# A change to a kernel

A Trainium2 kernel in raw Bass. Each change is traced through the code before it is run; then its result is given, and at the end why.

## The inputs

From the reference program:

~~~python
D_MODEL = 1024
BATCH = 1
SEQ = 512
DEPTH = 2
MEM_LEN = 256
EPS = 1e-6
NEG_INF = -1e30
FORCE_SCORE = 1e4
POOL_WIDTH = D_MODEL // 2
POOL_WINDOWS = (2, 4, 8, 16)
POOL_GROUPS = len(POOL_WINDOWS)
POOL_GROUP_DIM = POOL_WIDTH // POOL_GROUPS
DN_WIDTH = D_MODEL - POOL_WIDTH
DN_HEAD_DIM = 128
DN_HEADS = DN_WIDTH // DN_HEAD_DIM
DN_CONV = 4
DN_CHUNK = 64
A_SIZES = (POOL_WIDTH, DN_WIDTH, DN_WIDTH, DN_WIDTH, DN_WIDTH, DN_HEADS, DN_HEADS)
IN_A_COLS = POOL_WIDTH + 4 * DN_WIDTH + 2 * DN_HEADS
NSA_HEAD_DIM = 64
NSA_HEADS = D_MODEL // NSA_HEAD_DIM
NSA_GROUPS = 4
NSA_REP = NSA_HEADS // NSA_GROUPS
NSA_KV = NSA_GROUPS * NSA_HEAD_DIM
CMP_LEN = 32
CMP_STRIDE = 16
CMP_HIDDEN = 2 * NSA_HEAD_DIM
SLC_LEN = 64
SLC_TOP = 16
WINDOW = 512
NSA_QBLOCK = 32
C_SIZES = (D_MODEL, NSA_KV, NSA_KV, NSA_KV, NSA_KV, NSA_KV, NSA_KV, 3 * NSA_HEADS)
IN_C_COLS = D_MODEL + 6 * NSA_KV + 3 * NSA_HEADS
XA_HEADS = 4
XA_HEAD_DIM = D_MODEL // XA_HEADS
FF_DIM = 4 * D_MODEL
def setup_inputs(seed=0):
    out = dict(first_inputs(seed))
    for name, value in second_inputs(seed + 1).items():
        if name != "x":
            out[name + "_2"] = value
    return out
def setup_inputs(seed=0):
    import zlib
    import numpy as np
    out = dict(_drawn_inputs(seed))
    spreads = {}
    factors = {'c_pe_k': 8.0,
     'xa_ln': 8.0,
     'xa_mem_ln': 4.777,
     'a_q_gain_2': 8.0,
     'a_k_gain_2': 8.0,
     'a_sinks_2': 8.0,
     'b_conv_b_2': 8.0,
     'c_gamma_2': 8.0}
    for name, (base, spread) in spreads.items():
        noise = np.random.default_rng([zlib.crc32(name.encode()), seed]).standard_normal(out[name].shape)
        drawn = base * np.exp(spread * noise) if base else spread * noise
        out[name] = jnp.asarray(drawn.astype(out[name].dtype))
    for name, factor in factors.items():
        out[name] = (out[name] * factor).astype(out[name].dtype)
    return out
~~~

## The kernel

This version passes the check below. Parts that the changes do not touch are left out, as marked.

~~~python
from contextlib import ExitStack
import concourse.bass as bass
from concourse import mybir
F32 = mybir.dt.float32
U32 = mybir.dt.uint32
ALU = mybir.AluOpType
ACT = mybir.ActivationFunctionType
AX = mybir.AxisListType
P = 128
D = 1024
KB = D // P
T1 = 512
# ... lines 13 to 18 left out
NT2 = (T2 + P - 1) // P
# ... lines 20 to 29 left out
LIN = {}
# ... lines 31 to 33 left out
    LIN[_n] = dict(tiles=_tiles, ks=_ks, T=_T, tile0=_tile, unit0=_unit, units=_units)
# ... lines 35 to 37 left out
def evacuated(name):
    return 2 + LIN[name]["unit0"] + LIN[name]["units"]
# ... lines 40 to 47 left out
CONST_AT = {}
# ... lines 49 to 58 left out
PARAM_AT = {}
# ... lines 60 to 64 left out
NARROW = {"beta": (0, 4), "alpha": (4, 4), "nsa_gate": (8, 48), "ig": (56, 8), "fg": (64, 8)}
# ... lines 66 to 68 left out
NORM = {}
def _norm(name, per, groups):
    global _b, _g
    before = list(NORM.values())[-1]["group0"] if NORM else 0
    NORM[name] = dict(per=per, groups=groups, block0=_b, group0=_g, index=len(NORM), before=before)
# ... lines 74 to 78 left out
for _l in range(2):
    if _l:
        _norm("c", 8, 1)
    _norm(f"mem{_l}", 8, 1)
    _norm(f"xa{_l}", 8, 1)
    _norm(f"ff{_l}", 8, 1)
_norm("final", 8, 1)
_norm("A0", 8, 1)
_norm("A0_qk", 1, 10)
_norm("B", 8, 1)
_norm("B_h", 2, 8)
_norm("C", 8, 1)
# ... lines 91 to 96 stand in the diff
    return NORM[name]["index"] + 1
def spread_before(name):
    return sum(N["groups"] for N in NORM.values() if N["groups"] > 1 and N["index"] < NORM[name]["index"])
def pieces(t0):
    h = T2 // 2
    return [(c, max(t0, c * h), (c + 1) * h) for c in range(2) if max(t0, c * h) < (c + 1) * h]
def pair(view, T):
    return view if T <= 512 else view.rearrange("p (c t) -> p c t", c=2)
def build(nc, x_in, mem_in, meta_in, w_tiles, w_narrow, w_cmp, consts, pick_halves, params, out, stop=None):
    ctx = ExitStack()
    with ctx:
        def sb(name, shape, dt=F32):
            return ctx.enter_context(nc.sbuf_tensor(name, shape, dt))
        def sem(name):
            return ctx.enter_context(nc.semaphore(name))
        resid = sb("resid", [P, KB, T2])
        xn = sb("xn", [P, KB * T2])
        ring = [sb(f"ring{j}", [P, KB, NTW]) for j in range(2)]
        Z = sb("Z", [P, 32 * T2])
        AUX = sb("AUX", [P, 20 * T2])
        SCR = sb("SCR", [P, 12 * T2])
# ... lines 118 to 121 left out
        PL = ctx.enter_context(nc.psum_tensor("PL", [P, 4, 512], F32))
        PX = ctx.enter_context(nc.psum_tensor("PX", [P, 4, 512], F32))
        def K(name, a=0, b=None):
            at, w = CONST_AT[name]
            return cst[:, at + a:at + (w if b is None else b)]
        def K2(name, width):
            at = CONST_AT[name][0]
            return cst[:, at:at + width]
        def Q(name, a=0, b=None):
            at, w = PARAM_AT[name]
            return par[:, at + a:at + (w if b is None else b)]
        def blocks(buf, T, at=0, n=None):
            n = (buf.shape[1] // T - at) if n is None else n
            return buf[:, at * T:(at + n) * T].rearrange("p (b t) -> p b t", t=T)
        Z1, Z2 = blocks(Z, T1, 0, 32), blocks(Z, T2, 0, 32)
        X1, X2 = blocks(xn, T1, 0, 8), blocks(xn, T2, 0, 8)
        A1, A2 = blocks(AUX, T1, 0, 20), blocks(AUX, T2, 0, 20)
        S1, S2 = blocks(SCR, T1, 0, 12), blocks(SCR, T2, 0, 12)
# ... lines 140 to 145 stand in the diff
        ring_in = [sem("ring_in0"), sem("ring_in1")]
        lin_done = sem("lin_done")
        psum_free = sem("psum_free")
        ff_hid = sem("ff_hid")
        gate_done = sem("gate_done")
        norm_sq = sem("norm_sq")
# ... lines 152 to 157 stand in the diff
        act_step = sem("act_step")
        t_ps = sem("t_ps")
        t_sb = sem("t_sb")
        mile = sem("mile")
        amile = sem("amile")
        pick_in = sem("pick_in")
        pads = sem("pads")
# ... lines 165 to 172 left out
        o_done = sem("o_done")
# ... lines 174 to 184 left out
        hg_kt, hg_ktsb, hg_o, hg_osb, hg_ds, hg_st = (
            sem(n) for n in ("hg_kt", "hg_ktsb", "hg_o", "hg_osb", "hg_ds", "hg_st"))
# ... lines 187 to 190 left out
        N_S, N_BANK = 4, 3
# ... lines 192 to 256 left out
        vpad_a = Z[:, 20 * T2:20 * T2 + 3840].rearrange("p (k g c) -> p k g c", k=5, g=4)
# ... lines 258 to 279 left out
        JOBS, job0, group0 = {}, {}, {}
# ... lines 281 to 318 left out
        pick64 = AUX[0:20, 0:1280]
# ... lines 320 to 327 left out
        ML_USES = ["row", "row", "piece"]
# ... lines 329 to 332 left out
        def ml_bank(n, kind="row"):
            at = [i for i, k in enumerate(ML_USES) if k == kind][n - 1]
            return PX[:, at % 2, :]
        def last_of_half(j, c):
            return j == max(J for J, C, _a, _e in ML_PIECES if C == c)
        AC = AUX[:, 0:8 * T2].rearrange("p (h t) -> p h t", h=8)
# ... lines 339 to 347 left out
        def psb(Pt, b, T):
            return Pt[:, b, 0:T] if T <= 512 else Pt[:, b:b + 2, 0:T // 2]
        def halves(T):
            return [(0, 0, T)] if T <= 512 else [(0, 0, T // 2), (1, T // 2, T)]
        def norm_spec(name):
            L = lambda n, i, w=8: [Q(n, w * i + b, w * i + b + 1) for b in range(w)]
            r1b, r2b = [res1[:, b, :] for b in range(8)], [resid[:, b, :] for b in range(8)]
            x1b, x2b = [X1[:, b, :] for b in range(8)], [X2[:, b, :] for b in range(8)]
            if name == "a":
                return r1b, x1b, L("a_ln", 0), 1.0 / D, T1
# ... lines 358 to 364 stand in the diff
            if name == "final":
                return r1b, r1b, L("final_ln", 0), 1.0 / D, T1
            if name in ("A0", "B", "C", "A1"):
                return r2b, x2b, L("norm_gain", ("A0", "B", "C", "A1").index(name)), 1.0 / D, T2
            if name == "dn_qk":
                bl = [A1[:, b, :] for b in range(8)]
                return bl, bl, [float(P) ** -0.5] * 4 + [1.0] * 4, 1.0, T1
            if name == "dn_o":
                bl = [A1[:, 4 + b, :] for b in range(4)]
                return bl, bl, [Q("o_norm")] * 4, 1.0 / P, T1
            if name in ("A0_qk", "A1_qk"):
                i = int(name[1])
                bl = [Z2[:, b, :] for b in range(10)]
                return bl, bl, [Q("q_gain", i, i + 1)] * 8 + [Q("k_gain", i, i + 1)] * 2, 1.0 / 64, T2
            if name == "B_h":
                bl = [Z2[:, 16 + b, :] for b in range(16)]
                return bl, bl, L("b_h_gain", 0, 16), 1.0 / 256, T2
            if name == "C_o":
                bl = [Z2[:, b, :] for b in range(8)]
                return bl, bl, L("c_o_gain", 0), 1.0 / P, T2
        def evac(name):
            if name in ("a_in", "c_in"):
                return "copy", Z1[:, 0:20, :]
            if name in ("a_out", "c_out", "xo0", "xo1", "f20", "f21"):
                return "add", res1
            if name[:2] == "xk":
                return "copy", xk
            if name[:2] == "xv":
                return "copy", xv
            if name[:2] == "xq":
                return "copy", Z1[:, 0:8, :]
            if name[:2] == "f1":
                return "relu2", Z1
            if name in ("A0_in", "A1_in"):
                return "copy", Z2[:, 0:12, :]
            if name in ("B_in", "C_in"):
                return "copy", Z2
            if name in ("A0_z", "A1_z"):
                return "gate", Z2[:, 12:20, :]
            if name in ("B_og", "B_z"):
                return "gate", Z2[:, 16:32, :]
            if name == "C_z":
                return "gate", Z2[:, 0:8, :]
            return "add", resid
        def lin_src(name):
            T = LIN[name]["T"]
            if name[:2] in ("xk", "xv"):
# ... lines 412 to 417 stand in the diff
                return Z2[:, 12:20, :]
            if name == "B_out":
                return Z2[:, 16:32, :]
            if name == "C_out":
                return Z2[:, 0:8, :]
            return X2
        LAYERS = ["delta", "mem0", "ff0", "nsa", "mem1", "ff1", "final", "win0", "mlstm", "hgrn", "win1"]
        if stop is not None:
            LAYERS = LAYERS[:LAYERS.index(stop) + 1]
        LAST_LIN = {"delta": "a_out", "mem0": "xo0", "ff0": "f20", "nsa": "c_out", "mem1": "xo1", "ff1": "f21",
                    "final": "f21", "win0": "A0_out", "mlstm": "B_out", "hgrn": "C_out", "win1": "A1_out"}
        last_tile = LIN[LAST_LIN[LAYERS[-1]]]["tile0"] + LIN[LAST_LIN[LAYERS[-1]]]["tiles"]
        def layer_done(k):
# ... lines 431 to 436 stand in the diff
            def load(n, j):
                sp.dma_start(ring[j][:], w_tiles[bass.ds(n, 1)].rearrange("a p (k n) -> (a p) k n", k=KB)
                             ).then_inc(ring_in[j], 16)
            load(0, 0)
            load(1, 1)
            with sp.Fori(1, last_tile // 2) as i:
                for j in range(2):
                    sp.wait_ge(lin_done, 4 * i + 2 * j - 2)
                    load(2 * i + j, j)
            s, v = layer_done(len(LAYERS) - 1)
# ... lines 447 to 450 left out
        def _(pe):
            nt = [0]
            def t_step():
# ... lines 454 to 457 left out
                return PX[:, n % 4, :]
            def norm(name, ready=()):
                src, dst, gain, inv, T = norm_spec(name)
                N = NORM[name]
                G = N["groups"]
                at = 2 * (N["index"] % 2)
# ... lines 464 to 469 stand in the diff
                if name in ("A0_qk", "A1_qk"):
                    rows, lhs, pick = 2 * G, lambda b: K("sum_row64", 18 - 2 * b, 38 - 2 * b), pick64
                elif G > 1:
                    rows, lhs, pick = G, lambda b: K("sum_row", 7 - b // N["per"], 7 - b // N["per"] + G), K("pick")
                for b in range(n_blocks):
                    bb = N["block0"] + b
                    pe.wait_ge(norm_sq, bb + 1)
                    for c, a, e in halves(T):
                        mm = pe.matmul(PX[0:rows, at + c, 0:e - a], lhs(b), sq_buf[:, bb % 4, a:e],
                                       start=b == 0, stop=b == n_blocks - 1)
                    mm.then_inc(norm_sq_used, 1)
                if G == 1:
                    return
                pe.wait_ge(norm_rows, rooted(name))
                if name in ("A0_qk", "A1_qk"):
                    pe.wait_ge(pick_in, 16 * (int(name[1]) + 1))
                for g in range(G):
                    if g >= 2:
                        pe.wait_ge(norm_done, N["group0"] + g - 1)
                    for c, a, e in halves(T):
                        mm = pe.matmul(PX[:, 2 * (g % 2) + c, 0:e - a], pick[0:rows, P * g:P * g + P],
                                       std_buf[0:rows, N["index"] % 2, a:e], start=True, stop=True)
                    mm.then_inc(norm_bc, 1)
            def linear(name, ready):
                L = LIN[name]
                T, ks = L["T"], L["ks"]
                src = lin_src(name)
                for s, v in ready:
                    pe.wait_ge(s, v)
                step = max(2, ks)
                with pe.Fori(0, L["tiles"] // step) as i:
                    for t in range(step):
                        kc = t % ks
                        pe.wait_ge(ring_in[t % 2], (L["tile0"] // 2 + t // 2 + 1) * 16 + i * (8 * step))
                        for h in range(2):
                            if kc == 0:
                                pe.wait_ge(psum_free, L["unit0"] + 2 * (t // ks) + h + 1 + i * (2 * step // ks))
                            for k in range(KB):
                                for c, a, e in halves(T):
                                    mm = pe.matmul(PL[:, 2 * h + c, 0:e - a], ring[t % 2][:, k, P * h:P * h + P],
                                                   src[:, KB * kc + k, a:e],
                                                   start=kc == 0 and k == 0, stop=kc == ks - 1 and k == KB - 1)
                            mm.then_inc(lin_done, 1)
            def attention(name):
# ... lines 514 to 533 left out
                def values(n):
# ... lines 535 to 537 left out
                    if job["first"] and G >= 2:
                        pe.wait_ge(o_done, G - 1)
# ... lines 540 to 555 left out
            def delta():
                norm("a")
                linear("a_in", [(norm_done, normed("a"))])
                for name in ("beta", "alpha"):
                    at, w = NARROW[name]
# ... lines 561 to 569 left out
                pe.wait_ge(norm_done, normed("dn_qk"))
# ... lines 571 to 652 left out
            def memory(l, before):
                norm(f"mem{l}")
                linear(f"xk{l}", [(norm_done, normed(f"mem{l}"))])
                linear(f"xv{l}", [])
                norm(f"xa{l}")
                linear(f"xq{l}", [(norm_done, normed(f"xa{l}"))])
                pe.wait_ge(norm_std, rooted(f"xa{l}"))
                pe.wait_ge(psum_free, evacuated(f"xq{l}"))
# ... lines 661 to 666 left out
                attention(f"mem{l}")
                linear(f"xo{l}", [(o_done, group0[f"mem{l}"] + 16)])
            def feed_forward(l):
                norm(f"ff{l}")
                linear(f"f1{l}", [(norm_done, normed(f"ff{l}"))])
                linear(f"f2{l}", [(ff_hid, 32 * (l + 1))])
            def nsa():
                norm("c")
# ... lines 675 to 680 stand in the diff
                pe.wait_ge(psum_free, evacuated("c_in"))
                for blk in (8, 9, 10, 11):
                    ps = t_step()
                    pe.matmul(ps, K("half_swap"), Z1[:, blk, :], start=True, stop=True).then_inc(t_ps, 1)
                pe.wait_ge(t_sb, nt[0])
                pe.wait_ge(cmp_in, 16)
                for x in range(2):
# ... lines 688 to 702 left out
                for blk in (12, 16):
                    for b in range(2):
                        ps = t_step()
                        pe.matmul(ps, K("half_swap"), Z1[:, blk + b, :], start=True, stop=True).then_inc(t_ps, 1)
# ... lines 707 to 718 left out
            def window(i):
                n = f"A{i}"
                norm(n)
                linear(n + "_in", [(norm_done, normed(n))])
                pe.wait_ge(psum_free, evacuated(n + "_in"))
                norm(n + "_qk")
                pe.wait_ge(norm_done, normed(n + "_qk"))
                for b in range(10):
# ... lines 727 to 729 left out
                    for c, a, e in halves(T2):
                        mm = pe.matmul(PX[:, 2 * (r % 2) + c, 0:e - a], K("rope_swap"), Z2[:, b, a:e], start=True, stop=True)
                    mm.then_inc(rope_ps, 1)
                pe.wait_ge(rope_sb, 10 * i + 10)
                for j in range(NT2):
                    w = min(P, T2 - P * j)
                    ps = t_step()
                    for b in range(2):
                        mm = pe.transpose(ps[0:w, P * b:P * b + P], Z2[:, 10 + b, P * j:P * j + w], ident)
                    mm.then_inc(t_ps, 1)
                for b in range(2):
                    for c, a, e in halves(T2):
# ... lines 742 to 753 stand in the diff
                        ps = t_step()
                        for k in range(KB):
                            mm = pe.matmul(ps[0:w, 0:e - a], nar[:, k, at:at + w], X2[:, k, a:e], start=k == 0, stop=k == KB - 1)
                        mm.then_inc(t_ps, 1)
                pe.wait_ge(psum_free, evacuated("B_in"))
                for j in range(NT2):
# ... lines 760 to 767 left out
                for j in range(NT2):
# ... lines 769 to 829 left out
            def hgrn():
                norm("C")
                linear("C_in", [(norm_done, normed("C"))])
                pe.wait_ge(norm_std, rooted("C"))
                pe.wait_ge(psum_free, evacuated("C_in"))
# ... lines 835 to 868 left out
                def output(h, c):
# ... lines 870 to 873 left out
                    m = NT2 * h + c
                    if m >= 2:
                        pe.wait_ge(hg_osb, m - 1)
                    o = PL[:, 1 + 2 * (m % 2), 0:w]
                    pe.wait_ge(hg_st, (NT2 - 1) * h + c) if m else None
# ... lines 879 to 882 left out
                    if c < NT2 - 1:
                        pe.matmul(PL[:, 2, 0:P], kTt[h % 2][:, c, :], vt_c[:, c, P * h:P * h + P],
                                  start=True, stop=True).then_inc(hg_ds, 1)
                for h in range(8):
                    for v in range(NL):
                        level(h, v)
                        if v == 3:
                            keys_turned(h)
                        if h and 2 <= v < 2 + NT2:
                            output(h - 1, v - 2)
                for c in range(NT2):
# ... lines 894 to 900 stand in the diff
                if layer == "delta":
                    delta()
                elif layer in ("mem0", "mem1"):
                    memory(int(layer[3]), k)
                elif layer in ("ff0", "ff1"):
                    feed_forward(int(layer[2]))
                elif layer == "nsa":
                    nsa()
                elif layer == "final":
                    norm("final")
                elif layer in ("win0", "win1"):
                    window(int(layer[3]))
                elif layer == "mlstm":
                    mlstm()
                else:
                    hgrn()
        @block.scalar
        def _(act):
# ... lines 919 to 921 left out
                ins.then_inc(act_step, 1)
                act.wait_ge(act_step, own[0])
            nt = [0]
            am = [0]
            def t_step():
                n = nt[0]
# ... lines 928 to 943 stand in the diff
                act.activation(pair(std_buf[0:rows, N["index"] % 2, 0:T], T), psb(PX[0:rows], 2 * (N["index"] % 2), T),
                               ACT.Sqrt, scale=inv, bias=K("eps", 0, 1)[0:rows]).then_inc(norm_std, 1)
            def gate(name, func):
                L = LIN[name]
                T = L["T"]
                with act.Fori(0, L["tiles"] // 2) as i:
                    for r in range(4):
                        act.wait_ge(lin_done, 2 * L["tile0"] + r + 1 + i * 4)
                        act.wait_ge(gate_done, GATE0[name] + r - 1 + i * 4)
                        act.activation(pair(gate_tmp[:, r % 2, 0:T], T), psb(PL, 2 * (r % 2), T), func).then_inc(psum_free, 1)
            def attention(name):
                jobs, J0 = JOBS[name], job0[name]
                def exps(n):
# ... lines 957 to 959 left out
                    if job["sink"] is not None:
                        act.activation(es[b][0:nq], Q("sinks", job["sink"], job["sink"] + 1)[0:nq], ACT.Exp,
                                       bias=nm[b][0:nq])
                    if job["tab"] is not None:
                        src, scale = Sbuf[b], -1.0
                    else:
                        src, scale = sc_bank[J % N_BANK], job["scale"]
# ... lines 967 to 991 left out
            def delta(ready):
                norm("a", ready)
                for b in range(12):
                    act.wait_ge(conv_done, b + 1)
                    act.activation(A1[:, b, :], A1[:, b, :], ACT.Silu).then_inc(conv_act, 1)
# ... lines 997 to 1017 left out
                for dst in (ktm, vtm):
                    for c in range(4):
                        ps = t_step()
                        act.activation(dst[:, c], ps.rearrange("p (h d) -> p h d", h=4), ACT.Copy).then_inc(t_sb, 1)
# ... lines 1022 to 1026 left out
                for n in range(len(LEVELS) * 4):
# ... lines 1028 to 1030 left out
                    act.activation(Yb[n % 2], PX[:, n % 2, :].rearrange("p (h d) -> p h d", h=4), ACT.Copy).then_inc(dn_y, 1)
                for c in range(4):
# ... lines 1033 to 1035 left out
                    act.activation(VN, PX[:, 1, :].rearrange("p (h d) -> p h d", h=4), ACT.Copy).then_inc(st_vn, 1)
# ... lines 1037 to 1041 left out
            def memory(l, ready):
                norm(f"mem{l}", ready + [(mem_sem, 16 * (l + 1))])
# ... lines 1044 to 1049 left out
            def nsa(ready):
# ... lines 1051 to 1053 left out
                act.wait_ge(psum_free, evacuated("c_in"))
# ... lines 1055 to 1065 left out
                act.wait_ge(pads, 1)
# ... lines 1067 to 1085 left out
            def window(i, ready):
# ... lines 1087 to 1089 left out
                act.wait_ge(pads, 2 + i)
# ... lines 1091 to 1101 left out
            def mlstm(ready):
                norm("B", ready)
                for b in range(16):
                    act.wait_ge(conv_done, 12 + b + 1)
                    act.activation(Z2[:, b, :], sq_buf[:, b % 4, :], ACT.Silu, bias=Q("b_conv_b", b, b + 1)).then_inc(conv_act, 1)
# ... lines 1107 to 1157 left out
            def hgrn(ready):
# ... lines 1159 to 1162 left out
                for h in range(8):
                    act.wait_ge(psum_free, u0 + 3 + h)
                    act.activation(Z2[:, h, :], Z2[:, h, :], ACT.Silu).then_inc(hg_act, 1)
                for h in range(9):
                    if h < 8:
                        act.wait_ge(psum_free, u0 + 3 + 8 + h)
# ... lines 1169 to 1188 left out
                def output(h, c):
# ... lines 1190 to 1192 left out
                    act.activation(Z2[:, h, P * c:P * c + w], PL[:, 1 + 2 * (m % 2), 0:w], ACT.Copy).then_inc(hg_osb, 1)
# ... lines 1194 to 1218 left out
            act.sem_inc(psum_free, 2)
            act.wait_ge(io_in, 16 * IO_LOADS)
            for k, layer in enumerate(LAYERS):
                ready = [layer_done(k - 1)] if k else []
# ... lines 1223 to 1228 left out
                elif layer == "nsa":
                    nsa(ready)
                elif layer == "final":
                    norm("final", ready)
                elif layer in ("win0", "win1"):
                    window(int(layer[3]), ready)
                elif layer == "mlstm":
                    mlstm(ready)
                else:
                    hgrn(ready)
        @block.vector
        def _(dve):
# ... lines 1241 to 1243 left out
                ins.then_inc(dve_step, 1)
            def step(ins):
                counted(ins)
                dve.wait_ge(dve_step, own[0])
            nmile = [0]
            ntab = [0]
# ... lines 1250 to 1264 stand in the diff
                        rs = psb(PX, 2 * (g % 2), T)
                    for b in range(N["per"]):
                        i = g * N["per"] + b
# ... lines 1268 to 1279 stand in the diff
                per = max(2, ks)
                nu = 2 * per // ks
                if kind != "gate":
                    with dve.Fori(first, L["tiles"] // per) as i:
                        for r in range(nu):
                            dve.wait_ge(lin_done, 2 * (L["tile0"] + (r // 2) * ks + ks - 1) + r % 2 + 1 + i * (2 * per))
# ... lines 1286 to 1297 stand in the diff
                    with dve.Fori(0, L["tiles"] // per) as i:
                        for r in range(nu):
                            dve.wait_ge(psum_free, L["unit0"] + r + 3 + i * nu)
                            d = dst[:, bass.ds(i * nu + r, 1), :].rearrange("p a t -> p (a t)")
                            dve.tensor_tensor(d, d, gate_tmp[:, r % 2, 0:T], ALU.mult).then_inc(gate_done, 1)
            def attention(name):
                jobs, J0, G0 = JOBS[name], job0[name], group0[name]
                def bias_max(n):
                    job, J = jobs[n], J0 + n
                    nq, nk, b = job["nq"], job["nk"], J % N_S
                    if job["slope"] is not None:
# ... lines 1309 to 1313 left out
                    src = sc_bank[J % N_BANK][0:nq, 0:nk]
                    if job["tab"] is not None:
# ... lines 1316 to 1318 left out
                        dve.tensor_tensor_reduce(Sbuf[b][0:nq, 0:nk], job["tab"][0:nq], src, -job["scale"], first,
                                                 ALU.add, ALU.min, nm[b][0:nq]).then_inc(sc_max, 1)
# ... lines 1321 to 1333 left out
                def output(n):
# ... lines 1335 to 1341 left out
                    ins.then_inc(o_done, 1)
# ... lines 1343 to 1356 left out
            def delta():
                norm("a")
                wa, wb = A1[:, 12:16, :], A1[:, 16:20, :]
                def window_sum(lv):
                    src, dst = [(Z1[:, 0:4, :], wa), (wa, wb), (wb, wa), (wa, wb)][lv]
# ... lines 1362 to 1364 left out
                def mean_less_input(g):
                    w, win = (wa, wb)[g % 2][:, g, :], 2 << g
# ... lines 1367 to 1369 left out
                for u in range(LIN["a_in"]["units"]):
                    copy_out("a_in", u)
                    dve.wait_ge(psum_free, LIN["a_in"]["unit0"] + 3 + u)
# ... lines 1373 to 1419 left out
                def invert(n):
# ... lines 1421 to 1424 left out
                    dve.tensor_tensor(Um[:, c], Um[:, c], v(PL[:, 2 * (n % 2) + 1, :]), ALU.subtract).then_inc(dn_inv, 1)
# ... lines 1426 to 1451 left out
                dve.wait_ge(norm_done, normed("dn_o"))
                mark(dve.tensor_tensor(X1[:, 4:8, :], A1[:, 4:8, :], Z1[:, 16:20, :], ALU.mult))
                linear("a_out")
            def window(i):
# ... lines 1456 to 1459 left out
                for b in range(10):
# ... lines 1461 to 1465 left out
                    dve.tensor_tensor(Z2[:, b, :], Z2[:, b, :], tmp, ALU.add).then_inc(rope_sb, 1)
# ... lines 1467 to 1472 left out
            def mlstm():
                norm("B")
                for b in range(16):
                    copy_out("B_in", b)
                    dve.wait_ge(psum_free, LIN["B_in"]["unit0"] + 3 + b)
# ... lines 1478 to 1490 left out
                dve.wait_ge(t_sb, STEPS_BY["mlstm"])
# ... lines 1492 to 1516 left out
                for h in range(8):
                    D = Dbuf[h % 2]
# ... lines 1519 to 1547 left out
            def hgrn():
# ... lines 1549 to 1590 left out
                dve.wait_ge(t_sb, STEPS_BY["hgrn"])
                NL = len(LEVELS)
                def ends(h):
                    if h >= 2:
                        dve.wait_ge(hg_kt, h - 1)
                        dve.wait_ge(hg_o, NT2 * (h - 1))
                    A = AC[:, h, 0:T1].rearrange("p (c t) -> p c t", t=P)
                    dve.tensor_tensor(kD[h % 2][:, 0:T1].rearrange("p (c t) -> p c t", t=P),
                                      A[:, :, P - 1:P].broadcast_to([P, 4, P]), A, ALU.subtract).then_inc(hg_end, 1)
# ... lines 1600 to 1624 left out
                def fill(h, v):
# ... lines 1626 to 1628 left out
                    if v == 0:
                        if h >= 2:
                            dve.wait_ge(hg_o, NT2 * (h - 1))
                        counted(dve.tensor_tensor(att[:, 0:4, :], ps, K("ident").rearrange("p (a t) -> p a t", a=1)
                                                  .broadcast_to([P, 4, P]), ALU.mult))
                        dve.tensor_tensor(att[0:META, 4, 0:META], PX[0:META, 2 * (m % 2) + 1, 0:META],
                                          K("ident")[0:META, 0:META], ALU.mult).then_inc(hg_att, 1)
# ... lines 1636 to 1647 left out
                def state(h, c):
                    dve.wait_ge(hg_ds, (NT2 - 1) * h + c + 1)
                    if c == 0:
                        dve.tensor_copy(SH[0], PL[:, 2, 0:P]).then_inc(hg_st, 1)
                    else:
                        dve.wait_ge(hg_st, (NT2 - 1) * h + c)
                        dve.scalar_tensor_tensor(SH[c % 2], SH[(c - 1) % 2], eA[:, h, c:c + 1], PL[:, 2, 0:P],
                                                 ALU.mult, ALU.add).then_inc(hg_st, 1)
# ... lines 1656 to 1683 left out
            for layer in LAYERS:
                if layer == "delta":
                    delta()
                elif layer in ("mem0", "mem1"):
# ... lines 1688 to 1691 left out
                    norm(f"xa{l}")
                    linear(f"xq{l}")
                    attention(layer)
                    linear(f"xo{l}")
                elif layer in ("ff0", "ff1"):
                    norm(layer)
                    linear(f"f1{layer[2]}")
                    linear(f"f2{layer[2]}")
                elif layer == "nsa":
                    norm("c")
                    linear("c_in")
                    attention("nsa")
                    linear("c_out")
                elif layer == "final":
                    norm("final")
                elif layer in ("win0", "win1"):
                    window(int(layer[3]))
                elif layer == "mlstm":
                    mlstm()
                else:
# ... lines 1712 to 1738 stand in the diff
    c = {}
    c["ident"] = np.eye(P)
    c["ones"] = np.ones((P, P))
    c["rope_swap"] = (p[None, :] == (p // 64 * 64 + (p % 64 + 32) % 64)[:, None])
    c["half_swap"] = (p[None, :] == ((p + 64) % P)[:, None])
    d = np.arange(512)[None, :] - 384 - p[:, None]
    c["causal_dist"] = np.where(d <= 0, d, NEG)
# ... lines 1746 to 1754 left out
    inv = (np.float32(10000.0) ** (-np.arange(32, dtype=np.float32) / np.float32(32))).astype(np.float32)
    ang = (np.arange(T2, dtype=np.float32)[None, :] * inv[p % 32][:, None]).astype(np.float32)
# ... lines 1757 to 1764 left out
    halves = np.concatenate([np.arange(20)[:, None] == 2 * b + p[None, :] // 64 for b in range(10)], axis=1)
    return (np.ascontiguousarray(np.concatenate([np.asarray(c[n], np.float32) for n, _ in CONSTS], axis=1)),
            halves.astype(np.float32))
def kernel(**inputs):
# ... lines 1769 to 1772 left out
    def tiles(w):
# ... lines 1774 to 1811 left out
    consts, pick_halves = _constants()
# ... lines 1813 to 1822 left out
~~~

## The check

Each version is built for the chip and then run in the instruction-level simulator with its race detector on. The run must end, and the outputs must be finite and agree with the reference within bounds. A version can fail by a data race, a semaphore race, a deadlock, NaN or inf, wrong values, a read of memory that it has not written, or a refusal by the build. The simulator fills memory that was never written with NaN and refuses most reads of bytes that still belong to an earlier tile. The race detector takes semaphore waits and drains, with what follows from them, as order. Queue order serves between TensorE's matmuls and transposes, except in the row-tile case below; on another engine it does not order a compute instruction's write after an earlier compute instruction's read, whatever the distance. It also counts as data races, when nothing orders them, two engines on one PSUM bank and 32-partition quadrant, reads included; two matmuls from different row tiles of one tiling mode into one bank and quadrant; and two Pool instructions in which different Q7 cores both read or both write the same 16 partitions, the cores being counted from each operand's start partition. A wait on an engine's compute instruction covers its earlier compute instructions. Most reads of SBUF or PSUM bytes last written under another tensor's name are refused, padding included.

## Change 1, to the kernel above

~~~diff
--- before.py
+++ after.py
@@ -91,6 +91,15 @@
 _norm("C_o", 1, 8)
 _norm("A1", 8, 1)
 _norm("A1_qk", 1, 10)
+PREPARED_IN = {"mem0": "a_out", "xa0": "xv0", "ff0": "xo0", "c": "f20", "mem1": "c_out", "xa1": "xv1", "ff1": "xo1",
+               "A0": None, "B": "A0_out", "C": "B_out", "A1": "C_out"}
+SCALED_BY = {"xk0": "mem0", "xv0": "mem0", "xq0": "xa0", "f10": "ff0", "c_in": "c", "xk1": "mem1", "xv1": "mem1",
+             "xq1": "xa1", "f11": "ff1", "A0_in": "A0", "B_in": "B", "C_in": "C", "A1_in": "A1"}
+LAYER_OF = {"mem0": "mem0", "xa0": "mem0", "ff0": "ff0", "c": "nsa", "mem1": "mem1", "xa1": "mem1", "ff1": "ff1",
+            "A0": "win0", "B": "mlstm", "C": "hgrn", "A1": "win1"}
+WHOLE = {"c": "c_in", "A0": "A0_in", "B": "B_in", "C": "C_in", "A1": "A1_in"}
+def whole(name):
+    return list(WHOLE).index(name) + 1
 def normed(name):
     return NORM[name]["group0"] + NORM[name]["groups"]
 def rooted(name):
@@ -140,6 +149,7 @@
         res1 = resid[:, :, META:T2]
         ident = K("ident")
         sq_buf, std_buf, gate_tmp = S2[:, 4:8], S2[:, 8:10], S2[:, 10:12]
+        acc_buf = S2[:, 0, :]
         io_in = sem("io_in")
         mem_sem = sem("mem_sem")
         cmp_in = sem("cmp_in")
@@ -152,6 +162,7 @@
         norm_sq_used = sem("norm_sq_used")
         norm_std = sem("norm_std")
         norm_rows = sem("norm_rows")
+        xn_whole = sem("xn_whole")
         norm_bc = sem("norm_bc")
         norm_done = sem("norm_done")
         dve_step = sem("dve_step")
@@ -358,7 +369,7 @@
             if name == "c":
                 return r1b, x1b, L("c_ln", 0), 1.0 / D, T1
             if name[:2] in ("xa", "ff"):
-                return r1b, x1b, L(name[:2] + "_ln", int(name[2])), 1.0 / D, T1
+                return r1b, x1b if name[:2] == "xa" else [A1[:, 8 + b, :] for b in range(8)], L(name[:2] + "_ln", int(name[2])), 1.0 / D, T1
             if name[:3] == "mem":
                 return ([memx[:, b, :] for b in range(8)], [memn[:, b, :] for b in range(8)],
                         L("xa_mem_ln", int(name[3])), 1.0 / D, MEM)
@@ -412,6 +423,8 @@
                 return memn
             if name[:2] == "f2":
                 return Z1
+            if name[:2] == "f1":
+                return A1[:, 8:16, :]
             if T == T1:
                 return X1
             if name in ("A0_out", "A1_out"):
@@ -431,6 +444,10 @@
             if LAYERS[k] == "final":
                 return norm_done, normed("final")
             return psum_free, evacuated(LAST_LIN[LAYERS[k]])
+        PREPARES = {host: n for n, host in PREPARED_IN.items() if host and LAYER_OF[n] in LAYERS}
+        def factors(name):
+            T = norm_spec(name)[-1]
+            return std_buf[:, NORM[name]["index"] % 2, 0:T]
         block = ctx.enter_context(nc.Block())
         @block.sync
         def _(sp):
@@ -464,6 +481,12 @@
                 pe.wait_ge(t_sb, nt[0]) if nt[0] else None
                 if N["index"] >= 2:
                     pe.wait_ge(norm_std, N["index"] - 1)
+                if name in PREPARED_IN:
+                    pe.wait_ge(norm_sq_used, N["block0"] + 7)
+                    for c, a, e in halves(T):
+                        mm = pe.matmul(PX[:, at + c, 0:e - a], K("ones"), acc_buf[:, a:e], start=True, stop=True)
+                    mm.then_inc(norm_sq_used, 1)
+                    return
                 n_blocks = N["per"] * G
                 if G == 1:
                     rows, lhs = P, lambda b: K("ones")
@@ -675,6 +698,7 @@
                 linear("c_in", [(norm_done, normed("c"))])
                 at, w = NARROW["nsa_gate"]
                 ps = t_step()
+                pe.wait_ge(xn_whole, whole("c"))
                 for k in range(KB):
                     mm = pe.matmul(ps[0:w, 0:T1], nar[:, k, at:at + w], X1[:, k, :], start=k == 0, stop=k == KB - 1)
                 mm.then_inc(t_ps, 1)
@@ -742,12 +766,13 @@
                         ps = t_step()
                         pe.matmul(ps[:, 0:e - a], K("half_swap"), Z2[:, 8 + b, a:e], start=True, stop=True).then_inc(t_ps, 1)
                 attention(f"win{i}")
-                linear(n + "_z", [(o_done, group0[f"win{i}"] + 40)])
+                linear(n + "_z", [(o_done, group0[f"win{i}"] + 40), (xn_whole, whole(n))])
                 linear(n + "_out", [(gate_done, GATE0[n + "_z"] + 8)])
             def mlstm():
                 norm("B")
                 linear("B_in", [(norm_done, normed("B"))])
                 pe.wait_ge(norm_std, rooted("B"))
+                pe.wait_ge(xn_whole, whole("B"))
                 for name in ("ig", "fg"):
                     at, w = NARROW[name]
                     for c, a, e in halves(T2):
@@ -894,7 +919,7 @@
                     output(7, c)
                 pe.wait_ge(hg_st, (NT2 - 1) * 8)
                 norm("C_o")
-                linear("C_z", [(norm_done, normed("C_o")), (hg_osb, NT2 * 8)])
+                linear("C_z", [(norm_done, normed("C_o")), (xn_whole, whole("C")), (hg_osb, NT2 * 8)])
                 linear("C_out", [(gate_done, GATE0["C_z"] + 8)])
             pe.wait_ge(io_in, 16 * IO_LOADS)
             for k, layer in enumerate(LAYERS):
@@ -928,16 +953,37 @@
                 nt[0] += 1
                 act.wait_ge(t_ps, n + 1)
                 return PX[:, n % 4, :]
-            def norm(name, ready):
-                src, dst, gain, inv, T = norm_spec(name)
-                N = NORM[name]
-                for s, v in ready:
-                    act.wait_ge(s, v)
+            def squares(N, src, T):
                 for b in range(N["per"] * N["groups"]):
                     bb = N["block0"] + b
                     if bb >= 4:
                         act.wait_ge(norm_sq_used, bb - 3)
                     act.activation(sq_buf[:, bb % 4, 0:T], src[b], ACT.Square).then_inc(norm_sq, 1)
+            def norm(name, ready):
+                src, dst, gain, inv, T = norm_spec(name)
+                N = NORM[name]
+                if name in PREPARED_IN:
+                    host = PREPARED_IN[name]
+                    if host is None:
+                        for s, v in ready:
+                            act.wait_ge(s, v)
+                    else:
+                        act.wait_ge(lin_done, 2 * LIN[host]["tile0"] + 1)
+                    if N["block0"]:
+                        act.wait_ge(norm_sq_used, N["block0"])
+                    if name[:3] == "mem":
+                        act.wait_ge(mem_sem, 16 * (int(name[3]) + 1))
+                    for b in range(8):
+                        if host is not None and name[:2] not in ("me", "xa"):
+                            act.wait_ge(psum_free, LIN[host]["unit0"] + 3 + b)
+                        if b >= 5:
+                            act.wait_ge(norm_sq_used, N["block0"] + b - 4)
+                        sq = sq_buf[:, (N["block0"] + b) % 4, 0:T] if b else acc_buf[:, 0:T]
+                        act.activation(sq, src[b], ACT.Square).then_inc(norm_sq, 1)
+                else:
+                    for s, v in ready:
+                        act.wait_ge(s, v)
+                    squares(N, src, T)
                 act.wait_ge(norm_sq_used, N["block0"] + N["per"] * N["groups"])
                 act.wait_ge(norm_done, N["before"]) if N["before"] else None
                 rows = P if N["groups"] == 1 else 20 if "_qk" in name and name[0] == "A" else N["groups"]
@@ -1250,15 +1296,36 @@
             def mark(ins):
                 ins.then_inc(mile, 1)
                 nmile[0] += 1
+            def add_squares(name, b):
+                N, T = NORM[name], norm_spec(name)[-1]
+                dve.wait_ge(norm_sq, N["block0"] + b + 1)
+                if b >= 2:
+                    dve.wait_ge(norm_sq_used, N["block0"] + b - 1)
+                dve.tensor_tensor(acc_buf[:, 0:T], acc_buf[:, 0:T], sq_buf[:, (N["block0"] + b) % 4, 0:T],
+                                  ALU.add).then_inc(norm_sq_used, 1)
+            def prepare(name, b):
+                src, dst, gain, inv, T = norm_spec(name)
+                ins = dve.tensor_scalar(dst[b], src[b], gain[b], None, ALU.mult)
+                if b == 7:
+                    ins.then_inc(norm_done, 1)
+                if b >= 2:
+                    add_squares(name, b - 1)
+                if b == 7:
+                    add_squares(name, 7)
             def norm(name):
                 src, dst, gain, inv, T = norm_spec(name)
                 N = NORM[name]
                 rows = P if N["groups"] == 1 else 20 if "_qk" in name and name[0] == "A" else N["groups"]
                 rs = std_buf[0:rows, N["index"] % 2, 0:T]
+                if name in PREPARED_IN and PREPARED_IN[name] is None:
+                    for b in range(8):
+                        prepare(name, b)
                 dve.wait_ge(norm_std, rooted(name))
                 dve.reciprocal(rs, rs).then_inc(norm_rows, 1)
                 if N["groups"] == 1:
                     dve.wait_ge(norm_rows, rooted(name))
+                if name in PREPARED_IN:
+                    return
                 for g in range(N["groups"]):
                     if N["groups"] > 1:
                         dve.wait_ge(norm_bc, spread_before(name) + g + 1)
@@ -1268,12 +1335,39 @@
                         o, x = (dst[i], src[i]) if N["groups"] == 1 else (pair(dst[i], T), pair(src[i], T))
                         ins = dve.scalar_tensor_tensor(o, x, gain[i], rs, ALU.mult, ALU.mult)
                     ins.then_inc(norm_done, 1)
+            def from_psum(name, d, ps):
+                kind, by = evac(name)[0], SCALED_BY.get(name)
+                f = pair(factors(by), LIN[name]["T"]) if by else None
+                if kind == "add":
+                    ins = dve.tensor_tensor(d, d, ps, ALU.add)
+                elif kind == "relu2":
+                    ins = dve.scalar_tensor_tensor(d, ps, 0.0, f, ALU.max, ALU.mult)
+                elif by:
+                    ins = dve.tensor_tensor(d, ps, f, ALU.mult)
+                else:
+                    ins = dve.tensor_scalar(d, ps, 1.0, None, ALU.mult)
+                ins.then_inc(psum_free, 1)
             def copy_out(name, u):
                 L = LIN[name]
-                dve.wait_ge(lin_done, 2 * L["tile0"] + u + 1)
-                dve.tensor_scalar(pair(evac(name)[1][:, u, :], L["T"]), psb(PL, 2 * (u % 2), L["T"]), 1.0, None,
-                                  ALU.mult).then_inc(psum_free, 1)
+                dve.wait_ge(lin_done, 2 * (L["tile0"] + (u // 2) * L["ks"] + L["ks"] - 1) + u % 2 + 1)
+                from_psum(name, pair(evac(name)[1][:, u, :], L["T"]), psb(PL, 2 * (u % 2), L["T"]))
+            def linear_preparing(name):
+                nxt = PREPARES[name]
+                own_source = nxt[:3] != "mem"
+                for u in range(8):
+                    copy_out(name, u)
+                    if own_source:
+                        dve.wait_ge(psum_free, LIN[name]["unit0"] + 3 + u)
+                        prepare(nxt, u)
+                    elif u >= 4:
+                        if u == 4:
+                            dve.wait_ge(mem_sem, 16 * (int(nxt[3]) + 1))
+                        for b in (2 * u - 8, 2 * u - 7):
+                            prepare(nxt, b)
             def linear(name, first=0):
+                if name in PREPARES:
+                    linear_preparing(name)
+                    return
                 L = LIN[name]
                 kind, dst = evac(name)
                 T, ks = L["T"], L["ks"]
@@ -1286,12 +1380,8 @@
                             d = dst[:, bass.ds(i * nu + r, 1), :]
                             d = d.rearrange("p a t -> p (a t)") if T <= 512 else d.rearrange("p a (c t) -> p (a c) t", c=2)
                             ps = psb(PL, 2 * (r % 2), T)
-                            if kind == "add":
-                                dve.tensor_tensor(d, d, ps, ALU.add).then_inc(psum_free, 1)
-                            elif kind == "copy":
-                                dve.tensor_scalar(d, ps, 1.0, None, ALU.mult).then_inc(psum_free, 1)
-                            else:
-                                dve.tensor_scalar(d, ps, 0.0, None, ALU.max).then_inc(psum_free, 1)
+                            from_psum(name, d, ps)
+                            if kind == "relu2":
                                 dve.wait_ge(psum_free, L["unit0"] + 3 + r + i * nu)
                                 dve.tensor_tensor(d, d, d, ALU.mult).then_inc(ff_hid, 1)
                 elif kind == "gate":
@@ -1712,27 +1802,42 @@
                     hgrn()
         @block.gpsimd
         def _(pool):
+            def finish_norm(name):
+                L = LIN[WHOLE[name]]
+                dst = norm_spec(name)[1]
+                pool.wait_ge(lin_done, 2 * (L["tile0"] + L["tiles"]))
+                pool.wait_ge(norm_rows, rooted(name))
+                for d in dst:
+                    ins = pool.tensor_tensor(d, d, factors(name), ALU.mult)
+                ins.then_inc(xn_whole, 1)
             if "mem0" in LAYERS:
                 pool.wait_ge(mile, 4)
                 pool.dma_start(memx, mem_in).then_inc(mem_sem, 16)
             if "nsa" in LAYERS:
+                pool.wait_ge(norm_rows, rooted("mem0"))
                 pool.wait_ge(norm_done, normed("mem0"))
                 pool.dma_start(w1, w_cmp).then_inc(cmp_in, 16)
                 pool.wait_ge(psum_free, evacuated("f20"))
                 nc.gpsimd.memset(vpad_s, 0.0)
                 nc.gpsimd.memset(vpad_w, 0.0)
                 nc.gpsimd.memset(cvpad, 0.0).then_inc(pads, 1)
+                finish_norm("c")
             if "mem1" in LAYERS:
                 pool.wait_ge(o_done, group0["nsa"] + 32)
                 pool.dma_start(memx, mem_in).then_inc(mem_sem, 16)
-            if "win0" in LAYERS:
-                pool.wait_ge(norm_done, normed("final"))
-                pool.dma_start(pick64, pick_halves).then_inc(pick_in, 16)
-                nc.gpsimd.memset(vpad_a, 0.0).then_inc(pads, 1)
-            if "win1" in LAYERS:
-                pool.wait_ge(psum_free, evacuated("C_out"))
-                pool.dma_start(pick64, pick_halves).then_inc(pick_in, 16)
-                nc.gpsimd.memset(vpad_a, 0.0).then_inc(pads, 1)
+            for i in range(2):
+                if f"win{i}" in LAYERS:
+                    if i == 0:
+                        pool.wait_ge(norm_done, normed("final"))
+                    else:
+                        pool.wait_ge(psum_free, evacuated("C_out"))
+                    pool.dma_start(pick64, pick_halves).then_inc(pick_in, 16)
+                    nc.gpsimd.memset(vpad_a, 0.0).then_inc(pads, 1)
+                    finish_norm(f"A{i}")
+                if i == 0 and "mlstm" in LAYERS:
+                    finish_norm("B")
+                if i == 0 and "hgrn" in LAYERS:
+                    finish_norm("C")
 def _constants():
     import numpy as np
     p = np.arange(P)
~~~

### Trace

1. Diff by hunk.
- Tables: PREPARED_IN, SCALED_BY, LAYER_OF, WHOLE.
- `acc_buf` is S2 block 0. New semaphore `xn_whole`.
- `ff` normalised output moves from X1 to A1[:, 8:16]; `lin_src("f1*")` follows it.
- PE `norm`: one ones-matmul over `acc_buf` replaces eight. PE waits on `xn_whole` precede the nsa gate, A*_z, the B narrow matmuls and C_z.
- ACT `norm`: prepared norms square into `acc_buf` (b=0) and `sq_buf` (b≥1), with host-dependent waits.
- DVE: `add_squares`, `prepare`, `from_psum`, `linear_preparing`. A prepared `norm` ends after the reciprocal.
- Pool: `finish_norm` scales xn by the factors, and the win blocks become a loop.

2. Algebra. The gain goes in before the matmul and the per-token factor at evacuation: `ps * f`. For relu2, `max(ps,0)*f` is squared, which equals relu(f·ps)² since f>0. Values agree. B_og, B_z, A*_z and C_z read xn after Pool has multiplied by `factors`, so gates need no scaling. `std_buf`, `acc_buf` and xn are SBUF, legal for Pool. Every `from_psum` has only one PSUM input.

3. Counts on `norm_sq_used`. The old code made 8 PE increments per norm. The new code makes DVE adds b=1..7 (7) and PE 1, which is 8. PE waits `N["block0"] + 7` and brings it to block0+8. Add b waits block0+b-1 for b≥2. Add 1 waits norm_sq ≥ block0+2, and ACT got there only after norm_sq_used ≥ block0. The increments of the two engines are therefore chained, so no wait can be met by the wrong one.

4. Slot reuse in `sq_buf`. Block b=5 uses the slot of b=1 and waits block0+1, which is add 1. Block 7 waits block0+3. Block 4 uses the slot b=0 would have had; the previous norm's use of it is covered by `act.wait_ge(norm_sq_used, N["block0"])`. An ordinary norm after a prepared one waits bb-3: at b=0 that is five uses of the previous norm, beyond add 4, which read that slot. At b=3 it is all eight. Closed.

5. Does early `norm_done` let ACT overwrite `std_buf` while factors are still in use? ACT's old guard `norm_done >= before` no longer proves this. Slot partners are two indices apart. A0's factors are read by Pool; B writes that slot only after lin_done of A0_out, and PE reached A0_out past A0_z, which waited `xn_whole`. B and C, C and A1, c and xa1 are covered the same way. mem0 is read through xv0, and ff0 writes after xo0 starts. xa0 is read by xq0, and c follows f20. These chains hold.

6. Host waits. For c in f20, ks>1, and `copy_out` now waits 2*(tile0+(u//2)*ks+ks-1)+u%2+1, the second or first half of the last K tile. At u=0 that is 2*(tile0+ks-1)+1, and at u=7 2*(tile0+4ks-1)+2, all of it. ACT waits unit0+3+b before reading residual block b, and DVE waits the same before `prepare`. For xa0, the residual was finished in a_out; PE cannot start xk0 before norm_done of mem0, which DVE raises after copy_out u=7. Closed.

7. Overwriting sources. During xo0, PE still reads X1, and the ff output goes to A1[8:16], so they do not meet. During f20 the source is Z1 and c goes to X1. A0_out, B_out and C_out read Z2 while X2 is rewritten after all its readers. Whether w1, xk or memn overlap A1[8:16] or S2 block 0 is in left-out lines; nothing can be concluded there. The added `norm_rows` wait before the w1 DMA covers ACT's squares and PE's sum of mem0.

8. Pool. `finish_norm` waits lin_done 2*(tile0+tiles), so PE has read the unscaled xn, and `norm_rows`, so the reciprocal is complete and DVE's earlier prepares with it. The order c, A0, B, C, A1 matches `whole`, values 1..5. Nothing later on Pool blocks an earlier need, so no cycle appears.

9. The case with no host is A0. In DVE `norm("final")`, source and destination are both r1b, that is res1 blocks of resid. Eight `scalar_tensor_tensor` write blocks 0..7 and only the last has `then_inc(norm_done, 1)`. Next is window(0), whose prepared norm runs `for b in range(8): prepare(name, b)`. The first instruction is `dve.tensor_scalar(dst[b], src[b], gain[b], None, ALU.mult)` with src resid[:, 0, :], T2 columns, overlapping the res1 columns just written.
Which wait stands between? Formerly `dve.wait_ge(norm_std, rooted("A0"))` came before any read of resid. ACT's sqrt stood behind its squares and those behind `ready`, norm_done of final, so the read was ordered after DVE's own writes. That wait now comes after the prepares.

10. How far does the gap reach? prepare(0), prepare(1) and the multiply of prepare(2) have no wait before them. After it, `add_squares(name, 1)` waits norm_sq ≥ block0+2, which ACT reaches only past norm_done of final. So reads of blocks 3..7 are ordered, and reads of blocks 0, 1 and 2 are not. The start of DVE's window is in left-out lines 1456-1459, which the change does not touch; the printed `norm` holds no wait there.

11. Is queue order enough on VectorE? The Trainium skill, on the DRAIN in the Vector engine page, says that it does not make a same-engine read-after-write safe, though one intervening op was measured to remove the stale read. Here block 0 was written eight instructions earlier, so values may come out right. The check, however, takes waits and drains as order, and, between compute instructions of one engine, queue order only for TensorE's matmuls and transposes, except in the row-tile case. The surrounding code agrees: `add_squares` waits for the previous add although a prepare and a copy stand between, and the reciprocal is followed by a `norm_rows` wait. In `linear_preparing` each own-source prepare waits psum_free, and the None branch has no counterpart.

12. Weighing. Counts, slots, factors and Pool order hold. The one open access is the DVE read of resid blocks 0..2 for A0 after the in-place final norm. It has the same shape on every schedule. The expected result is a reported data race at the start of win0. What remains in doubt is whether the detector accepts distant same-engine read-after-write, and whether a hidden line waits.

Verdict before the run: it fails with a data race (chance of passing: 27 in 100).

### Result

The version failed with a data race.

~~~text
RaceCondition: Single-core race (core 0)
READ(resid) without proper synchronization with prior op WRITE(resid) which is DVE instruction #1635, but this READ is only synchronized with DVE instructions through #1634.
Prior Instruction I-15272 : DVE TensorScalarPtr wait:S[norm_rows]>=11 out=[dt.float32@resid_set+16:[[4224, 128], [1, 512]]] in=[dt.float32@resid_set+16:[[4224, 128], [1, 512]], dt.float32@par_set+64:[[1069, 128], [1, 1]], dt.float32@SCR_set+4224:[[6336, 128], [1, 512]]] op0=AluOpType.mult reverse0=False op1=AluOpType.mult reverse1=False apply_transpose=False is_tensor_scalar_addr=False is_scalar_tensor_tensor=True is_tensor_tensor_scan=False negate_second_output=False 
Current Instruction I-15280 : DVE TensorScalarPtr out=[dt.float32@xn_set:[[4224, 128], [1, 528]]] in=[dt.float32@resid_set:[[4224, 128], [1, 528]], dt.float32@par_set+72:[[1069, 128], [1, 1]]] op0=AluOpType.mult reverse0=False op1=AluOpType.bypass reverse1=False apply_transpose=False is_tensor_scalar_addr=False is_scalar_tensor_tensor=False is_tensor_tensor_scan=False negate_second_output=False 
~~~

## Trying a fix

Steps 9 and 10 found it. I-15272 is the scaling of `resid` block 0 in `norm("final")`, DVE instruction #1635. I-15280 is A0's first `prepare` multiply, 528 columns of the same block, ordered only through #1634. A wait for `norm_done` of final before the prepares is missing.

~~~diff
--- before.py
+++ after.py
@@ -1319,4 +1319,5 @@
                 rs = std_buf[0:rows, N["index"] % 2, 0:T]
                 if name in PREPARED_IN and PREPARED_IN[name] is None:
+                    dve.wait_ge(norm_done, N["group0"])
                     for b in range(8):
                         prepare(name, b)
~~~

For A0, `N["group0"]` equals `normed("final")`, the count raised by the last of the eight in-place writes, so the wait orders all of them before `prepare(0)`. Only DVE increments `norm_done`, and that instruction is already issued, so neither a deadlock nor a semaphore race arises. The hosted own-source prepares already wait on `psum_free`. The remaining risk is a later fault in win0, mlstm or hgrn, where `acc_buf` or the factors may meet left-out lines. Chance of passing: 80 in 100.

The patched version passed the check.

The pass confirms that the wait orders A0's prepares after the in-place final norm and that no second fault was hidden in this check; the patched version was not run on a chip. The patch cures the fault. `prepare(0)` now waits for all eight writes, since `norm_done` is raised only by the last, and the prepares still stand ahead of the `norm_std` wait. The printed code shows no other place to mend.

## Why change 1 failed

The deciding rule comes from the check: waits and drains give order, and, between compute instructions of one engine, queue order serves only for TensorE's matmuls and transposes, except in the row-tile case. Before the change, `dve.wait_ge(norm_std, rooted(name))` preceded every Vector read of `resid` in A0's norm, and led through ACT's squares back to `norm_done` of final.

On a chip, harm is unlikely. The Trainium skill's Vector engine page says DRAIN does not make a same-engine read after write safe, but it measured that one intervening Vector op removes the stale read. Here seven stand between. The chip case is not run.

The trace in hindsight. Steps 9 to 11 decided it and hold: they name the in-place final norm, the first prepare of A0, the moved `norm_std` wait and the rule for same-engine order. The failing run settles both doubts of step 12: the detector does not accept this distant read after write, and the left-out lines 1456-1459 hold no wait that orders it. The run does not test blocks 1 and 2 of step 10 on their own, since the message stops at block 0. The overlaps left open in step 7 rest on unprinted lines, and the patched version passes with no complaint there.

To carry over. When work is hoisted ahead of a semaphore wait, check whether that wait also ordered the engine's own earlier writes. A hoisted Vector read of bytes that Vector itself wrote needs a wait or a drain that orders it after those writes, directly or through another engine, even with several instructions between.
